# A change to a kernel

A Trainium2 kernel in Tile. Each change is traced through the code before it is run; then its result is given, and at the end why.

## The inputs

From the reference program:

~~~python
D_MODEL = 1024
BATCH = 1
SEQ = 512
DEPTH = 1
GRID_W = 64
CTX_LEN = 256
HEAD_DIM = 64
ATTN_HEADS = 8
ATTN_KV_HEADS = 2
GQA_GROUP = ATTN_HEADS // ATTN_KV_HEADS
RET_HEADS = 8
ATTN_WIDTH = ATTN_HEADS * HEAD_DIM
KV_WIDTH = ATTN_KV_HEADS * HEAD_DIM
RET_WIDTH = RET_HEADS * HEAD_DIM
MIX_WIDTH = ATTN_WIDTH + RET_WIDTH
IN_PROJ_WIDTH = ATTN_WIDTH + 2 * KV_WIDTH + 4 * RET_WIDTH
SPLITS = (ATTN_WIDTH, ATTN_WIDTH + KV_WIDTH, ATTN_WIDTH + 2 * KV_WIDTH,
          ATTN_WIDTH + 2 * KV_WIDTH + RET_WIDTH, ATTN_WIDTH + 2 * KV_WIDTH + 2 * RET_WIDTH,
          ATTN_WIDTH + 2 * KV_WIDTH + 3 * RET_WIDTH)
FFN_HIDDEN = -(-8 * D_MODEL // (3 * 256)) * 256
N_MOD = 6
QBLOCK = 128
RET_CHUNK = 128
ROPE_BASE = 10000.0
ATTN_SCALE = HEAD_DIM ** -0.5
EPS = 1e-6
N_MIXERS = 2
N_HY_LAYERS = (DEPTH + N_MIXERS - 1) // N_MIXERS
N_ML_LAYERS = DEPTH // N_MIXERS
SHORT_W = 3
HY_EMB_BANDS = 16
HY_EMB_DIM = 1 + 2 * HY_EMB_BANDS
HY_FILTER_WIDTH = 64
ML_HEADS = 4
def setup_inputs(seed=0):
    out = dict(first_inputs(seed))
    for name, value in second_inputs(seed + 1).items():
        if name != "x":
            out[name + "_2"] = value
    return out
def setup_inputs(seed=0):
    import zlib
    import numpy as np
    out = dict(_drawn_inputs(seed))
    spreads = {}
    factors = {'g_post_mix': 3.685,
     'g_pre_ffn': 2.929,
     'g_post_ffn': 3.753,
     'q_norm_g': 8.0,
     'k_norm_g': 8.0,
     'mod_b_2': 3.708,
     'norm_g_2': 8.0,
     'final_g_2': 19.845,
     'hy_b_in_2': 8.0,
     'hy_sc_b_2': 8.0,
     'hy_f_b1_2': 8.0,
     'hy_f_b2_2': 8.0,
     'hy_f_b3_2': 7.363,
     'hy_freq_2': 8.0,
     'hy_b_out_2': 200.0,
     'ffn_conv_b_2': 58.98}
    for name, (base, spread) in spreads.items():
        noise = np.random.default_rng([zlib.crc32(name.encode()), seed]).standard_normal(out[name].shape)
        drawn = base * np.exp(spread * noise) if base else spread * noise
        out[name] = jnp.asarray(drawn.astype(out[name].dtype))
    for name, factor in factors.items():
        out[name] = (out[name] * factor).astype(out[name].dtype)
    return out
~~~

## The kernel

This version passes the check below. Parts that the changes do not touch are left out, as marked.

~~~python
import math
from contextlib import ExitStack
import numpy as np
import concourse.bass as bass
from concourse import mybir
from concourse.masks import make_identity
F32 = mybir.dt.float32
F32R = mybir.dt.float32r
AF = mybir.ActivationFunctionType
ALU = mybir.AluOpType
AX = mybir.AxisListType
PSUM = bass.MemoryType.PSUM
DRAM = bass.MemoryType.DRAM
D = 1024
N = 512
NCTX = 256
KD = 8
FH = 2816
EPS = 1e-6
C1 = 6.28125
C2 = 2.0 * math.pi - C1
MAGIC = 12582912.0
PI_LO = 3.1415925
NT4 = 28
NT2 = 12
PARTS1 = ((0, 6), (6, 11))
PARTS2 = ((0, 6), (6, 11))
def build(ctx, tc, d):
    nc = tc.nc
    V, A, G, PE = nc.vector, nc.scalar, nc.gpsimd, nc.tensor
    uid = [0]
    def nm(s):
        uid[0] += 1
        return f"{s}_{uid[0]}"
    const = ctx.enter_context(tc.tile_pool(name="const", bufs=1))
    tmp = ctx.enter_context(tc.tile_pool(name="tmp", bufs=2))
    dram = ctx.enter_context(tc.tile_pool(name="dram", bufs=1, space=DRAM))
    psp = ctx.enter_context(tc.tile_pool(name="psp", bufs=2, space=PSUM))
    def t4(shape, dt=F32):
        return tmp.tile(shape, dt, tag="t4", name=nm("t4"), bufs=NT4)
    def t2(shape, dt=F32):
        return tmp.tile(shape, dt, tag="t2", name=nm("t2"), bufs=NT2)
    def sm(shape, dt=F32):
        return tmp.tile(shape, dt, tag="sm", name=nm("sm"), bufs=12)
    def pa2():
        return psp.tile([128, 2, 512], F32, tag="pa", name=nm("pa"), bufs=2)
    def pb():
        return psp.tile([128, 512], F32, tag="pb", name=nm("pb"), bufs=3)
    def pg():
        return psp.tile([128, 512], F32, tag="pg", name=nm("pg"), bufs=1)
    def f(ap):
        return ap.bitcast(F32)
    def split(hi, lo, src):
        A.activation(hi, src, AF.Copy)
        V.tensor_tensor(lo, src, f(hi), op=ALU.subtract)
    def wload(view, shape, own=True):
        raw = tmp.tile(shape, F32, tag="raw", name=nm("raw"), bufs=4)
        nc.sync.dma_start(out=raw, in_=view)
        if own:
            hi = tmp.tile(shape, F32R, tag="hi", name=nm("hi"), bufs=4)
            lo = tmp.tile(shape, F32R, tag="lo", name=nm("lo"), bufs=4)
        else:
            hi, lo = t4(shape, F32R), t4(shape, F32R)
        split(hi, lo, raw)
        return hi, lo
    def mm3(ps, pairs, start=True, stop=True):
        ops = ([(a, c) for a, b, c, e in pairs] + [(a, e) for a, b, c, e in pairs]
               + [(b, c) for a, b, c, e in pairs])
        for i, (l, r) in enumerate(ops):
            PE.matmul(ps, l, r, start=start and i == 0, stop=stop and i == len(ops) - 1)
    def bcl(a, n):
        return a.rearrange("p (m o) -> p m o", o=1).to_broadcast([a.shape[0], a.shape[1], n])
    def hchunks(n):
        his, los = [], []
        for _ in range(n):
            a = t4([128, 2, 512], F32R)
            his.append(a[:, 0])
            los.append(a[:, 1])
        return his, los
    ident = const.tile([128, 128], F32, name="ident")
    make_identity(nc, ident)
    mhalf = const.tile([128, 8], F32, name="mhalf")
    G.memset(mhalf, -0.5)
    def rstd(out, ms):
        G.tensor_scalar(out, ms, 1.0, EPS, op0=ALU.mult, op1=ALU.add)
        G.tensor_tensor(out, out, mhalf[:, :out.shape[-1]], op=ALU.pow)
    tabs = {}
    def load_tabs(i0, i1):
        raws = {}
        for i in range(i0, i1):
            raws[i] = t2([128, 4, 128])
            nc.sync.dma_start(out=raws[i], in_=d["k_tab"][:, 4 * i:4 * i + 4])
        return raws
    def split_tabs(raws):
        for i, raw in raws.items():
            hl = t4([128, 2, 4, 128], F32R)
            split(hl[:, 0], hl[:, 1], raw)
            tabs[i] = hl
    def tb(i):
        return tabs[i // 4][:, 0, i % 4], tabs[i // 4][:, 1, i % 4]
    def load_tok(src, eng=None):
        t = t4([128, 1024])
        (eng or nc.sync).dma_start(out=t, in_=src)
        return t
    vrows = t2([128, 4, 128])
    nc.sync.dma_start(out=vrows, in_=d["p_rows"].rearrange("(b p) e -> p b e", p=128))
    cols = const.tile([128, 512], F32, name="cols")
    pcol = pb()
    for b in range(4):
        PE.transpose(pcol[:, 128 * b:128 * b + 128], vrows[:, b], ident)
    V.tensor_copy(cols, pcol)
    def col(key, i=0, w=1):
        return cols[:, _ROWS[key] + i:_ROWS[key] + i + w]
    fpar = t4([128, 708])
    for h in range(2):
        nc.sync.dma_start(out=fpar[64 * h:64 * h + 64], in_=d["p_filter"])
    sel12 = const.tile([12, 12, 32], F32, name="sel12")
    V.tensor_copy(sel12, ident[:12, :12].rearrange("p (a o) -> p a o", o=1).to_broadcast([12, 12, 32]))
    selr = const.tile([128, 4, 128], F32, name="selr")
    V.tensor_copy(selr, ident[:, 0:128:32].rearrange("p (a o) -> p a o", o=1).to_broadcast([128, 4, 128]))
    cm = const.tile([128, 2, 8, 32], F32, name="cm")
    V.memset(cm, 0.0)
    csl = const.tile([128, 24], F32, name="csl")
    A.activation(csl, cols[:, 0:24], AF.Silu)
    V.tensor_copy(cm[:, 0, :, 0], csl[:, 0:8])
    V.tensor_copy(cm[:, 0, :, 1], csl[:, 8:16])
    V.tensor_copy(cm[:, 1, :, 0], csl[:, 16:24])
    modc = const.tile([128, 2, 48], F32, name="modc")
    modcc = const.tile([128, 16], F32, name="modcc")
    mrow = {}
    def mod_round(blk, r):
        w = d["w_mod"] if blk == 0 else d["mod_w_2"]
        br = t2([12, 512])
        nc.sync.dma_start(out=br, in_=d["b_mod"] if blk == 0 else d["mod_b_2"])
        ps = pg()
        for k in range(8):
            raws = []
            for h in range(2):
                if blk + r == 0 and k >= 6:
                    raw = t4([128, 1024])
                else:
                    tag = ("raw", "hi", "lo")[k % 3] if blk + r == 0 else "raw"
                    raw = tmp.tile([128, 1024], F32, tag=tag, name=nm("raw"), bufs=4)
                nc.sync.dma_start(out=raw, in_=w[128 * k:128 * k + 128, 2048 * r + 1024 * h:2048 * r + 1024 * h + 1024])
                raws.append(raw)
            for g in range(4):
                PE.matmul(ps[32 * g:32 * g + 32], cm[:, blk, k], raws[g // 2][:, 512 * (g % 2):512 * (g % 2) + 512],
                          start=k == 0, stop=False, tile_position=(0, 32 * g))
            yield
        for g in range(4):
            PE.matmul(ps[32 * g:32 * g + 32], sel12[:, 4 * r + g], br, start=False, stop=True,
                      tile_position=(0, 32 * g))
        ms = tmp.tile([128, 512], F32, tag="ms", name=nm("ms"), bufs=4)
        V.tensor_copy(ms, ps)
        pt = pg()
        for q in range(4):
            PE.transpose(pt[:, 128 * q:128 * q + 128], ms[:, 128 * q:128 * q + 128], ident)
        src = pt.rearrange("p (q g e) -> p g q e", q=4, g=4)
        V.tensor_copy(modc[:, blk, 16 * r:16 * r + 16].rearrange("p (g q) -> p g q", g=4), src[:, :, :, 0])
        if blk == 0 and r == 0:
            V.tensor_copy(modcc.rearrange("p (g q) -> p g q", g=4), src[:, :, :, 1])
        mrow[blk, r] = ms
        yield
    def make_gate(blk, r, g0, gpost):
        dst = t4([128, 1024])
        for h in range(2):
            pg = pb()
            PE.matmul(pg, selr[:, g0 + h], mrow[blk, r], start=True, stop=True)
            o = slice(512 * h, 512 * h + 512)
            if gpost is None:
                A.activation(dst[:, o], pg, AF.Copy)
            else:
                V.tensor_tensor(dst[:, o], pg, gpost[:, o], op=ALU.mult)
        return dst
    scol = const.tile([128, 5, 8], F32, name="scol")
    def make_scale(i, sc, gk, g0=0):
        V.scalar_tensor_tensor(scol[:, i], sc, 1.0, col(gk, g0, 8), op0=ALU.add, op1=ALU.mult)
    wor = []
    def load_wor(ch2):
        t = t4([128, 2, 512])
        for h in range(2):
            src = d["hy_f_wout_2"].rearrange("k (w n) -> k w n", w=2)[:, :, 512 * ch2:512 * ch2 + 512]
            nc.sync.dma_start(out=t[64 * h:64 * h + 64], in_=src)
        wor.append(t)
    first = mod_round(0, 0)
    next(first)
    load_wor(0)
    negt = const.tile([128, 4], F32, name="negt")
    nc.sync.dma_start(out=negt, in_=d["k_negt"])
    delta = t4([128, 1024])
    nc.sync.dma_start(out=delta, in_=d["k_delta"].partition_broadcast(128))
    next(first)
    raws = load_tabs(0, 3)
    for _ in range(6):
        next(first)
    tok_in = {}
    for name, n in (("ctx", 2), ("x", 4)):
        for t in range(n):
            tok_in[name, t] = load_tok(d[name][128 * t:128 * t + 128])
    load_wor(1)
    fbt = fpar[:, 192:196]
    hcur = None
    for l in range(3):
        ps = pb()[:, 0:256]
        for h in range(2):
            p = slice(64 * h, 64 * h + 64)
            if l == 0:
                q = slice(64 * h, 64 * h + 33)
                PE.matmul(ps[p], fpar[q, 0:64], fpar[q, 196 + 256 * h:452 + 256 * h], start=True, stop=True,
                          tile_position=(64 * h, 64 * h))
            else:
                PE.matmul(ps[p], fpar[p, 64 * l:64 * l + 64], hcur[p], start=True, stop=True,
                          tile_position=(64 * h, 64 * h))
# ... lines 214 to 216 left out
        V.tensor_scalar(kq, u, 1.0 / (2.0 * math.pi), MAGIC, op0=ALU.mult, op1=ALU.add)
        V.tensor_scalar(kq, kq, MAGIC, None, op0=ALU.subtract)
        for cst in (C1, C2):
            V.scalar_tensor_tensor(u, kq, -cst, u, op0=ALU.mult, op1=ALU.add)
# ... lines 221 to 231 left out
    kspec = dram.tile([128, 4, 4, 2, 256], F32, name="kspec")
    ones = const.tile([128, 32], F32, name="ones")
    V.memset(ones, 1.0)
    FC = [0, 1, 2, 3]
    FCN = {2: 4, 3: 5}
    FS = [6, 7, 8, 9]
    FSN = {2: 10, 3: 11}
    def fwd_terms(part, name):
        base, neg = (FC, FCN) if part == 0 else (FS, FSN)
        r0 = 0 if name[0] == "P" else 1
        r1 = r0 + 2
        return [(base[r0], r0), (neg[r1] if name[1:] else base[r1], r1)]
    sinv = const.tile([128, 8], F32, name="sinv")
    f_ab, f_in = {}, {}
    def filter_in(q):
        wo = t4([128, 2, 2, 256], F32R)
        split(wo[:, 0], wo[:, 1], wor[q // 2][:, :, 256 * (q % 2):256 * (q % 2) + 256])
        win_ = t4([128, 4, 256])
        for r in range(4):
            A.activation(win_[:, r], delta[:, 256 * q:256 * q + 256], AF.Exp, scale=negt[:, r:r + 1])
        f_in[q] = wo, win_
# ... lines 253 to 262 left out
                            win_[:, r:r + 1].to_broadcast([128, 2, 256]), op=ALU.mult)
            if r == 0:
                V.memset(hv[0:1, 1], 0.0)
            hvs.append(hv)
        for r in range(4):
            sa = t2([128, 2, 256])
            for i, op in enumerate((ALU.add, ALU.subtract)):
                G.tensor_tensor(sa[:, i], hvs[r][:, 0], hvs[r][:, 1], op=op)
            sas.append(sa)
        for r in range(4):
            hl = t4([128, 2, 2, 256], F32R)
            split(hl[:, 0], hl[:, 1], sas[r])
            ab.append(hl)
        for r in range(4):
            av_ = t2([128, 512])
            A.activation(av_, hvs[r].rearrange("p w e -> p (w e)"), AF.Abs)
            avs.append(av_)
        ps = pb()
        for c in range(2):
            for n in range(8):
                PE.matmul(ps[:, 32 * c:32 * c + 32], avs[n // 2][:, 256 * (n % 2) + 128 * c:256 * (n % 2) + 128 * c + 128],
                          ones, start=n == 0, stop=n == 7)
        V.reciprocal(sinv[:, 2 * q:2 * q + 2], ps[:, 0:64:32])
        f_ab[q] = ab
    def filter_dft(q):
        ab = f_ab.pop(q)
        kb = [t4([128, 2, 2, 256]) for _ in range(2)]
        def tr(ps, part, tpart, name):
            mm3(ps, [(tb(ti)[0], tb(ti)[1], ab[r][:, 0, part], ab[r][:, 1, part]) for ti, r in fwd_terms(tpart, name)])
        for i, (pn_, qn_) in enumerate((("P", "Q"), ("P'", "Q'"))):
            ps = pa2()
            for part in range(2):
                o = slice(256 * part, 256 * part + 256)
                tr(ps[:, 0, o], part, part, pn_)
                tr(ps[:, 1, o], part, part if i == 0 else 1 - part, qn_)
            qs_ = t2([128, 512])
            if i == 0:
                A.activation(qs_, ps[:, 1], AF.Copy)
            else:
                A.activation(qs_[:, 0:256], ps[:, 1, 0:256], AF.Copy)
                A.activation(qs_[:, 256:512], ps[:, 1, 256:512], AF.Copy, scale=-1.0)
            for n, op in enumerate((ALU.add, ALU.subtract)):
                V.tensor_tensor(kb[n][:, i].rearrange("p a e -> p (a e)"), ps[:, 0], qs_, op=op)
        for n in range(2):
            nc.sync.dma_start(out=kspec[:, q, 2 * n:2 * n + 2], in_=kb[n])
    for _ in first:
        pass
    make_scale(0, modc[:, 0, 8:16], "g_pre_mix")
    make_scale(1, modcc[:, 8:16], "g_pre_mix")
    def fillers1():
        yield from mod_round(0, 1)
        yield from mod_round(0, 2)
        make_scale(2, modc[:, 0, 32:40], "g_pre_ffn")
    def fillers2():
        for r in range(3):
            yield from mod_round(1, r)
        make_scale(3, modc[:, 1, 8:16], "norm_g", 0)
        make_scale(4, modc[:, 1, 32:40], "norm_g", 8)
    filler = [fillers1(), fillers2()]
    def fill(i, n=1):
        for _ in range(n):
            next(filler[i], None)
    class NormT:
        def __init__(self, scale, bias, hi, lo):
            self.scale, self.bias, self.hi, self.lo, self.xh = scale, bias, hi, lo, {}
        def tile(self, t, src, keep=True):
            ss = sm([128, 2])
            xn = t4([128, 1024]) if keep else src
            junk = tmp.tile([128, 1024], F32, tag="junk", name=nm("junk"), bufs=1)
            A.activation(junk, src, AF.Square, scale=1.0 / 32, accum_out=ss[:, 0:1])
            rstd(ss[:, 1:2], ss[:, 0:1])
            V.tensor_scalar(xn, src, ss[:, 1:2], None, op0=ALU.mult)
            self.xh[t] = xn
        def pair(self, t):
            scale, bias = self.scale, self.bias
            o = slice(128 * (t - 1), 128 * (t - 1) + 256)
            for c0 in range(0, 8, 2):
                ps = pb()
                for c in range(c0, c0 + 2):
                    for u in range(2):
                        p0 = 256 * (c - c0) + 128 * u
                        PE.transpose(ps[:, p0:p0 + 128], self.xh[t - 1 + u][:, 128 * c:128 * c + 128], ident)
                hf = t2([128, 512])
                for c in range(c0, c0 + 2):
                    pc = ps[:, 256 * (c - c0):256 * (c - c0) + 256]
                    hc = hf[:, 256 * (c - c0):256 * (c - c0) + 256]
                    A.activation(self.hi[c][:, o], pc, AF.Identity, bias=bias[:, c:c + 1], scale=scale[:, c:c + 1])
                    V.tensor_scalar(hc, pc, scale[:, c:c + 1], bias[:, c:c + 1], op0=ALU.mult, op1=ALU.add)
                    eng = G if c0 % 4 == 2 else V
                    eng.tensor_tensor(self.lo[c][:, o], hc, f(self.hi[c][:, o]), op=ALU.subtract)
    c_hi, c_lo = [], []
    for _ in range(4):
        t = t4([128, 2, 2, 256], F32R)
        c_hi += [t[:, 0, i] for i in range(2)]
        c_lo += [t[:, 1, i] for i in range(2)]
    split_tabs(raws)
    filter_in(0)
    for q in range(5):
        if q < 3:
            filter_in(q + 1)
        if q < 4:
            filter_taps(q)
        if q > 0:
            filter_dft(q - 1)
    ntc = NormT(scol[:, 1], modcc[:, 0:8], c_hi, c_lo)
    for t in range(2):
        ntc.tile(t, tok_in["ctx", t], keep=False)
    h_hi, h_lo = hchunks(8)
    nt = NormT(scol[:, 0], modc[:, 0, 0:8], h_hi, h_lo)
    for t in range(4):
        nt.tile(t, tok_in["x", t], keep=False)
# ... lines 374 to 378 left out
    pbc = const.tile([128, 144], F32, name="pbc")
# ... lines 380 to 386 left out
    rpos = const.tile([128, 4], F32, name="rpos")
    nc.sync.dma_start(out=rpos, in_=d["k_rpos"])
    lg = const.tile([128, 2, 8], F32, name="lg")
    A.activation(lg, pbc[:, 128:144].rearrange("p (a e) -> p a e", a=2), AF.Exp)
    V.tensor_scalar(lg, lg, -1.0, None, op0=ALU.mult)
    qdec = const.tile([128, 8, 2], F32, name="qdec")
    kdec = const.tile([128, 8, 2], F32, name="kdec")
    for i in range(2):
        A.activation(qdec[:, :, i], lg[:, i], AF.Exp, scale=rpos[:, i:i + 1])
        A.activation(kdec[:, :, i], lg[:, i], AF.Exp, scale=rpos[:, 2 + i:3 + i])
    V.tensor_scalar(kdec, kdec, 0.125, None, op0=ALU.mult)
    cdec = const.tile([128, 8], F32, name="cdec")
    for i in range(2):
# ... lines 400 to 411 left out
    def proj(c0, w, toks):
        out = {}
        big = [pa2(), pa2()]
        for t in toks:
            out[t] = pb() if t in ("c0", "c1") else big[t // 2][:, t % 2]
        ks = 1024 // w
        for k0 in range(0, 8, ks):
            wh, wl = wload(win[:, k0:k0 + ks, c0:c0 + w], [128, ks, w])
            for t in toks:
                xh, xl, u = (c_hi, c_lo, int(t[1])) if t in ("c0", "c1") else (h_hi, h_lo, t)
                s = slice(128 * u, 128 * u + 128)
                mm3(out[t][:, :w], [(xh[k0 + k][:, s], xl[k0 + k][:, s], wh[:, k], wl[:, k]) for k in range(ks)],
                    start=k0 == 0, stop=k0 + ks == 8)
        return out
    def rope_apply(out, src, cosb, sinb, nh):
        s3 = src.rearrange("p (h e) -> p h e", h=nh)
        bc = lambda a: a.rearrange("p (o e) -> p o e", o=1).to_broadcast([128, nh, 64])
        a = t2([128, nh, 64])
        b = t2([128, nh, 64])
        V.tensor_tensor(a, s3, bc(cosb), op=ALU.mult)
        V.tensor_tensor(b, s3, bc(sinb), op=ALU.mult)
        G.tensor_tensor(out[:, :, 0:32], a[:, :, 0:32], b[:, :, 32:64], op=ALU.subtract)
        G.tensor_tensor(out[:, :, 32:64], b[:, :, 0:32], a[:, :, 32:64], op=ALU.add)
    def T4(dst, src_of, eng=None):
        pt = pb()
        for c in range(4):
            PE.transpose(pt[:, 128 * c:128 * c + 128], src_of(c), ident)
        A.activation(dst, pt.rearrange("p (c e) -> p c e", c=4), AF.Copy)
    ALLT = ["c0", "c1", 0, 1, 2, 3]
    vr = [t4([128, 2, 512]) for _ in range(2)]
    vrc = t4([128, 2, 512])
    vch = lambda k: vrc[:, int(k[1])] if k in ("c0", "c1") else vr[k // 2][:, k % 2]
    pv = proj(1792, 512, ALLT)
    for t in ALLT:
        A.activation(vch(t), pv[t], AF.Copy)
    kT = [t4([128, 4, 256]) for _ in range(2)]
    st = [t4([128, 2, 512]) for _ in range(2)]
    stn = lambda n: st[n // 2][:, n % 2]
    pk = proj(1280, 512, ["c0", "c1", 0, 3, 1, 2])
    kfb = {}
    cur = [None]
    def state_step(s, cf, cb):
        ps = pb()
# ... lines 455 to 465 left out
        if s < 4:
# ... lines 467 to 469 left out
            A.activation(stn(4 - s)[64:128], cur[0][64:128], AF.Copy)
        else:
            V.tensor_tensor(stn(3)[0:64], dec[0:64], ps[0:64], op=ALU.add)
            V.tensor_tensor(stn(0)[64:128], dec[64:128], ps[64:128], op=ALU.add)
    for ta, tb_, steps in (("c0", "c1", (0, 1)), (0, 3, (2,)), (1, 2, (3, 4))):
        for t in (ta, tb_):
            ps = pk[t]
            kfb[t] = t4([128, 8, 2, 64])
            if t in ("c0", "c1"):
                for i in range(2):
                    V.tensor_tensor(kfb[t][:, :, i], ps.rearrange("p (h e) -> p h e", h=8), bcl(kdec[:, :, i], 64), op=ALU.mult)
            else:
                kn = t2([128, 8, 64])
                rope_apply(kn, ps, rope[:, 0, t], rope[:, 1, t], 8)
                for i in range(2):
                    G.tensor_tensor(kfb[t][:, :, i], kn, bcl(kdec[:, :, i], 64), op=ALU.mult)
                T4(kT[t // 2][:, :, 128 * (t % 2):128 * (t % 2) + 128],
                   lambda c: kn[:, 2 * c:2 * c + 2].rearrange("p h e -> p (h e)"))
        for i, s in enumerate(steps):
            state_step(s, ta if i == 0 else tb_, tb_ if i == 0 else ta)
    pq = proj(768, 512, [0, 1, 2, 3])
    qn, qT, qfT = {}, {}, {}
    for t in range(4):
        qn_ = t2([128, 8, 64])
        rope_apply(qn_, pq[t], rope[:, 0, t], rope[:, 1, t], 8)
        qT[t] = t2([128, 4, 128])
        T4(qT[t], lambda c: qn_[:, 2 * c:2 * c + 2].rearrange("p h e -> p (h e)"))
        qfb = t4([128, 8, 2, 64])
        for i in range(2):
            G.tensor_tensor(qfb[:, :, i], qn_, bcl(qdec[:, :, i], 64), op=ALU.mult)
        qfT[t] = t4([128, 8, 128])
        for hh in range(2):
            T4(qfT[t][:, 4 * hh:4 * hh + 4], lambda c: qfb[:, 4 * hh + c].rearrange("p i e -> p (i e)"))
    rhl = [t4([128, 2, 4, 128], F32R) for _ in range(4)]
    r_hi = [lambda t, c=c: rhl[t][:, 0, c] for c in range(4)]
    r_lo = [lambda t, c=c: rhl[t][:, 1, c] for c in range(4)]
    pg_ = proj(2304, 512, [0, 1, 2, 3])
    sgate = [t4([128, 2, 512]) for _ in range(2)]
# ... lines 508 to 510 left out
    def r_score(t):
        am = t4([128, 8, 128])
        for hh in range(2):
            pt = pb()
            for c in range(4):
                p0 = 64 * hh
                PE.matmul(pt[:, 128 * c:128 * c + 128], kT[t // 2][p0:p0 + 64, c, 128 * (t % 2):128 * (t % 2) + 128],
                          qT[t][p0:p0 + 64, c], start=True, stop=True)
            V.tensor_tensor(am[:, hh:8:2], pt.rearrange("p (c e) -> p c e", c=4), mask[:, hh:8:2], op=ALU.mult)
        ams[t] = am
    def r_out(t):
        po = pb()
        for h in range(8):
            s = slice(64 * h, 64 * h + 64)
            PE.matmul(po[:, s], ams[t][:, h], vr[t // 2][:, t % 2, s], start=True, stop=False)
            PE.matmul(po[:, s], qfT[t][:, h], stn(t)[:, s], start=False, stop=True)
        o3 = po.rearrange("p (h e) -> p h e", h=8)
        mu = sm([128, 3, 8])
        V.tensor_reduce(mu[:, 0], o3, axis=AX.X, op=ALU.add)
        V.tensor_scalar(mu[:, 0], mu[:, 0], 1.0 / 64, None, op0=ALU.mult)
        oc = t2([128, 8, 64])
        V.tensor_tensor(oc, o3, bcl(mu[:, 0], 64), op=ALU.subtract)
        sq = t2([128, 8, 64])
        A.activation(sq, oc, AF.Square, scale=0.125)
        V.tensor_reduce(mu[:, 1], sq, axis=AX.X, op=ALU.add)
        rstd(mu[:, 2], mu[:, 1])
        sg = sgate[t // 2][:, t % 2]
        G.tensor_tensor(oc, oc, bcl(mu[:, 2], 64), op=ALU.mult)
        V.tensor_tensor(sg, sg, oc.rearrange("p h e -> p (h e)"), op=ALU.mult)
    def r_trans(t):
        sg = sgate[t // 2][:, t % 2]
        pt = pb()
        for c in range(4):
            PE.transpose(pt[:, 128 * c:128 * c + 128], sg[:, 128 * c:128 * c + 128], ident)
        hl = rhl[t]
        p3 = pt.rearrange("p (c e) -> p c e", c=4)
        A.activation(hl[:, 0], p3, AF.Copy)
        V.tensor_tensor(hl[:, 1], p3, f(hl[:, 0]), op=ALU.subtract)
    akT = [[t4([128, 2, 384], F32R) for _ in range(2)] for _ in range(2)]
    av = [t4([128, 3, 2, 128], F32R) for _ in range(2)]
    pkv = proj(512, 256, ALLT)
    def akv(t):
        ps = pkv[ALLT[t]]
        ss = sm([128, 2, 2])
        sq = t2([128, 128])
        A.activation(sq, ps[:, 0:128], AF.Square, scale=0.125)
        V.tensor_reduce(ss[:, 0], sq.rearrange("p (h e) -> p h e", h=2), axis=AX.X, op=ALU.add)
        rstd(ss[:, 1], ss[:, 0])
        kn = t2([128, 2, 64])
        if t < 2:
            V.tensor_tensor(kn, ps[:, 0:128].rearrange("p (h e) -> p h e", h=2),
                            qkg[:, 1].rearrange("p (o e) -> p o e", o=1).to_broadcast([128, 2, 64]), op=ALU.mult)
        else:
            rope_apply(kn, ps[:, 0:128], ropeg[:, 1, 0, t - 2], ropeg[:, 1, 1, t - 2], 2)
        kf = t2([128, 2, 64])
        V.tensor_tensor(kf, kn, bcl(ss[:, 1], 64), op=ALU.mult)
        kk = t2([128, 2, 2, 2, 64], F32R)
        A.activation(kk[:, :, 0], kf.rearrange("p h (o e) -> p h o e", o=1).to_broadcast([128, 2, 2, 64]), AF.Copy)
        for i in range(2):
            V.tensor_tensor(kk[:, :, 1, i], kf, f(kk[:, :, 0, 0]), op=ALU.subtract)
        pt = pb()
        for g in range(2):
            for l in range(2):
                o = 256 * g + 128 * l
                PE.transpose(pt[:, o:o + 128], f(kk[:, g, l]).rearrange("p i e -> p (i e)"), ident)
        for g in range(2):
            A.activation(akT[g][t // 3][:, :, 128 * (t % 3):128 * (t % 3) + 128],
                         pt[:, 256 * g:256 * g + 256].rearrange("p (l e) -> p l e", l=2), AF.Copy)
        vps = ps[:, 128:256].rearrange("p (h e) -> p h e", h=2)
        va = av[t // 3][:, t % 3]
        A.activation(va[:, :, 0:64], vps, AF.Copy)
        V.tensor_tensor(va[:, :, 64:128], vps, f(va[:, :, 0:64]), op=ALU.subtract)
    r_score(0)
    r_out(0)
    r_score(1)
    for t in range(6):
        akv(t)
        if t == 1:
            r_out(1)
            r_score(2)
        if t == 3:
            r_trans(0)
            r_out(2)
            r_score(3)
        fill(0)
    aqT = [t4([128, 2, 512], F32R) for _ in range(4)]
    paq = proj(0, 512, [0, 1, 2, 3])
    def aq(t):
        ps = paq[t]
        ss = sm([128, 2, 8])
        sq = t2([128, 512])
        A.activation(sq, ps, AF.Square, scale=0.125)
        V.tensor_reduce(ss[:, 0], sq.rearrange("p (h e) -> p h e", h=8), axis=AX.X, op=ALU.add)
        rstd(ss[:, 1], ss[:, 0])
        qn_ = t2([128, 8, 64])
        rope_apply(qn_, ps, ropeg[:, 0, 0, t], ropeg[:, 0, 1, t], 8)
        qf = t2([128, 8, 64])
        V.tensor_tensor(qf, qn_, bcl(ss[:, 1], 64), op=ALU.mult)
        qs = t4([128, 8, 128], F32R)
        A.activation(qs[:, :, 0:64], qf, AF.Copy)
        V.tensor_tensor(qs[:, :, 64:128], qf, f(qs[:, :, 0:64]), op=ALU.subtract)
        for hh in range(2):
            pt = pb()
            for c in range(4):
                PE.transpose(pt[:, 128 * c:128 * c + 128], f(qs[:, 4 * hh + c]), ident)
            for c2 in range(2):
                A.activation(aqT[2 * hh + c2][:, :, 128 * t:128 * t + 128],
                             pt[:, 256 * c2:256 * c2 + 256].rearrange("p (c e) -> p c e", c=2), AF.Copy)
    aq(0)
    r_trans(1)
    r_out(3)
    aq(1)
    r_trans(2)
    aq(2)
    r_trans(3)
    aq(3)
    def rowvec(key):
        t = t4([128, 1024])
        nc.sync.dma_start(out=t, in_=d[key].partition_broadcast(128))
        return t
    m_hi, m_lo = hchunks(4)
    att = {}
    steps = [(h, qh, u) for h in range(8) for qh in range(2) for u in range(2)]
    pns, pTs = {}, {}
    def a_score(h, qh, u):
        g, t = h // 4, 2 * qh + u
        s2 = pa2()
        for kh in range(2):
            for l in range(2):
                PE.matmul(s2[:, kh, 0:384], aqT[h // 2][:, h % 2, 128 * t:128 * t + 128], akT[g][kh][:, l],
                          start=l == 0, stop=l == 1)
        mx = sm([128, 4])
        V.tensor_reduce(mx[:, 0:1], s2[:, :, 0:384], axis=AX.XY, op=ALU.max)
        V.tensor_scalar(mx[:, 1:2], mx[:, 0:1], -0.125, None, op0=ALU.mult)
        pn = t4([128, 2, 384])
        A.activation(pn, s2[:, :, 0:384], AF.Exp, bias=mx[:, 1:2], scale=0.125, accum_out=mx[:, 2:3])
        V.reciprocal(mx[:, 3:4], mx[:, 2:3])
        G.tensor_scalar(pn, pn, mx[:, 3:4], 1.0, op0=ALU.mult, op1=ALU.mult)
        pns[h, qh, u] = pn
    def a_trans(h, qh, u):
        if u == 0:
            pTs[h, qh] = [[t4([128, 3, 256], F32R) for _ in range(2)] for _ in range(2)]
        pT = pTs[h, qh]
        pn = pns.pop((h, qh, u))
        for kh in range(2):
            pt = pb()
            for c in range(3):
                PE.transpose(pt[:, 128 * c:128 * c + 128], pn[:, kh, 128 * c:128 * c + 128], ident)
            p3 = pt[:, :384].rearrange("p (c e) -> p c e", c=3)
            o = slice(128 * u, 128 * u + 128)
            A.activation(pT[kh][0][:, :, o], p3, AF.Copy)
            V.tensor_tensor(pT[kh][1][:, :, o], p3, f(pT[kh][0][:, :, o]), op=ALU.subtract)
    def a_out(h, qh):
        pT = pTs.pop((h, qh))
        if h % 2 == 0 and qh == 0:
            att[h // 2] = t2([128, 512])
        po = pb()[:, 0:256]
        n = 0
        for i in range(2):
            for kc in range(6):
                PE.matmul(po, av[kc // 3][:, kc % 3, h // 4], pT[kc // 3][i][:, kc % 3], start=n == 0, stop=n == 11)
                n += 1
        lo = t2([64, 256])
        A.activation(lo, po[64:128], AF.Copy)
        V.tensor_tensor(att[h // 2][64 * (h % 2):64 * (h % 2) + 64, 256 * qh:256 * qh + 256], po[0:64], lo, op=ALU.add)
        if h % 2 == 1 and qh == 1:
            split(m_hi[h // 2], m_lo[h // 2], att.pop(h // 2))
    LAG = 2
    for i in range(len(steps) + LAG + 1):
        if i < len(steps):
            a_score(*steps[i])
        if 0 <= i - LAG < len(steps):
            a_trans(*steps[i - LAG])
        if i - LAG - 1 >= 0 and steps[i - LAG - 1][2] == 1:
            a_out(*steps[i - LAG - 1][:2])
        if i % 2 == 1:
            fill(0)
    fill(0, 99)
    def at(a, t):
        return a(t) if callable(a) else a[:, 128 * t:128 * t + 128]
    def out_mm(ps, w, hi, lo, k0, t, nk):
        mm3(ps, [(at(hi[k0 + k], t), at(lo[k0 + k], t), w[0][:, k], w[1][:, k]) for k in range(2)],
            start=k0 == 0, stop=k0 + 2 == nk)
    def out_load(view, k, hf):
        return wload(view[:, k:k + 2, 512 * hf:512 * hf + 512], [128, 2, 512])
    def out_part(view, hi, lo, nk, n0, finish):
        for hf in range(2):
            big = pa2()
            po = [big[:, 0], big[:, 1]]
            if hf == 0:
                big = pa2()
                po += [big[:, 0], big[:, 1]]
            else:
                po += [pb(), pb()]
            for k0 in range(0, nk, 2):
                w = out_load(view, n0 + k0, hf)
                for t in range(4):
                    out_mm(po[t], w, hi, lo, k0, t, nk)
                if k0 % 4 == 2:
                    fill(1)
            for t in range(4):
                finish(t, hf, po[t])
    def out_last(view, hi, lo, nk, n0, finish):
        po = [[pb(), pb()], [pb(), pg()]]
        for p in range(2):
            if p == 1:
                for t in range(2):
                    big = pa2()
                    po.append([big[:, 0], big[:, 1]])
            for k0 in range(0, nk, 2):
                ws = [out_load(view, n0 + k0, hf) for hf in range(2)]
                for t in (2 * p, 2 * p + 1):
                    for hf in range(2):
                        out_mm(po[t][hf], ws[hf], hi, lo, k0, t, nk)
                if p == 1 and k0 in (0, 2):
                    finish(k0 // 2, po[k0 // 2])
        for t in (2, 3):
            finish(t, po[t])
    gate = make_gate(0, 1, 0, rowvec("g_post_mix"))
    xt = [load_tok(d["x"][128 * t:128 * t + 128]) for t in range(4)]
    f_hi, f_lo = hchunks(8)
    nt0 = NormT(scol[:, 2], modc[:, 0, 24:32], f_hi, f_lo)
    xsave = dram.tile([512, 1024], F32, name="xsave")
    def finish(t, po):
        ss = sm([128, 4])
        for h in range(2):
            junk = t2([128, 512])
            A.activation(junk, po[h], AF.Square, scale=1.0 / 32, accum_out=ss[:, h:h + 1])
        V.tensor_scalar(ss[:, 2:3], ss[:, 0:1], ss[:, 1:2], EPS, op0=ALU.add, op1=ALU.add)
        G.tensor_tensor(ss[:, 3:4], ss[:, 2:3], mhalf[:, 0:1], op=ALU.pow)
        for h in range(2):
            o = slice(512 * h, 512 * h + 512)
            g_ = t2([128, 512])
            V.scalar_tensor_tensor(g_, po[h], ss[:, 3:4], gate[:, o], op0=ALU.mult, op1=ALU.mult)
            V.tensor_tensor(xt[t][:, o], xt[t][:, o], g_, op=ALU.add)
        nc.sync.dma_start(out=xsave[128 * t:128 * t + 128], in_=xt[t])
        nt0.tile(t, xt[t])
        if t == 1:
            nt0.pair(1)
    out_last(d["w_out"].rearrange("(k p) n -> p k n", p=128), m_hi + r_hi, m_lo + r_lo, 8, 0, finish)
    def up_pair(view, c0, hi, lo, ps):
        for k0 in range(0, 8, 4):
            wh, wl = wload(view[:, k0:k0 + 4, c0:c0 + 256], [128, 4, 256])
            for i in range(2):
                s = slice(128 * i, 128 * i + 128)
                mm3(ps[i], [(wh[:, k, s], wl[:, k, s], hi[k0 + k], lo[k0 + k]) for k in range(4)],
                    start=k0 == 0, stop=k0 == 4)
            if k0 == 0:
                fill(1)
        return ps
    def up_first(view, cs, hi, lo, pss, mid):
        ws = [[wload(view[:, k0:k0 + 4, c0:c0 + 256], [128, 4, 256]) for k0 in (0, 4)] for c0 in cs]
        for th in range(2):
            o = slice(256 * th, 256 * th + 256)
            for w, ps in zip(ws, pss):
                for i in range(2):
                    s = slice(128 * i, 128 * i + 128)
                    mm3(ps[i][:, o], [(w[k // 4][0][:, k % 4, s], w[k // 4][1][:, k % 4, s], hi[k][:, o], lo[k][:, o])
                                      for k in range(8)])
            if th == 0:
                mid()
    def pairs_ps():
        big = pa2()
        return [big[:, 0], big[:, 1]], [pb(), pb()]
    def ffn(hi, lo, w_up, w_dn, act, part_done, start, finish, parts, mid):
        upv = w_up.rearrange("(k p) n -> p k n", p=128)
        dnv = w_dn.rearrange("(k p) n -> p k n", p=128)
        for part, (p0, p1) in enumerate(parts):
            nch = 2 * (p1 - p0)
            hh, hl = [], []
            for jp in range(p0, p1):
                a_, b_ = hchunks(2)
                hh += a_
                hl += b_
                cs = (FH + 256 * jp, 256 * jp)
                pss = pairs_ps()
                if jp == 0:
                    up_first(upv, cs, hi, lo, pss, mid)
                else:
                    for c0, ps in zip(cs, pss):
                        up_pair(upv, c0, hi, lo, ps)
                if jp == 0:
                    fill(1, 2)
                for i in range(2):
                    j = 2 * jp + i
                    act(j, pss[1][i], pss[0][i], hh[j - 2 * p0], hl[j - 2 * p0])
            if part == len(parts) - 1:
                fill(1, 99)
                start()
                out_last(dnv, hh, hl, nch, 2 * p0, finish)
            else:
                out_part(dnv, hh, hl, nch, 2 * p0, part_done)
    def act1(j, ap, bp, oh, ol):
        s = t2([128, 512])
        A.activation(s, ap, AF.Silu)
        V.tensor_tensor(s, s, bp, op=ALU.mult)
        split(oh, ol, s)
    y, un = {}, {}
    u_hi, u_lo = [], []
    nt1 = NormT(scol[:, 3], modc[:, 1, 0:8], u_hi, u_lo)
    def part1(t, hf, ps):
        if hf == 0:
            y[t] = t4([128, 1024])
        A.activation(y[t][:, 512 * hf:512 * hf + 512], ps, AF.Copy)
    def start1():
        un["gate"] = make_gate(0, 2, 2, rowvec("g_post_ffn"))
        un["x"] = [load_tok(xsave[128 * t:128 * t + 128]) for t in range(4)]
    def finish1(t, po):
        ss = sm([128, 2])
        for h in range(2):
            o = slice(512 * h, 512 * h + 512)
            V.tensor_tensor(y[t][:, o], po[h], y[t][:, o], op=ALU.add)
        junk = tmp.tile([128, 1024], F32, tag="junk", name=nm("junk"), bufs=1)
        A.activation(junk, y[t], AF.Square, scale=1.0 / 32, accum_out=ss[:, 0:1])
        rstd(ss[:, 1:2], ss[:, 0:1])
        V.scalar_tensor_tensor(y[t], y[t], ss[:, 1:2], un["gate"], op0=ALU.mult, op1=ALU.mult)
        V.tensor_tensor(y[t], un["x"][t], y[t], op=ALU.add)
        nc.sync.dma_start(out=xsave[128 * t:128 * t + 128], in_=y[t])
        nt1.tile(t, y[t])
        if t == 1:
            h, l = hchunks(8)
            u_hi.extend(h)
            u_lo.extend(l)
            nt1.pair(1)
    ffn(f_hi, f_lo, d["w_ffn_in"], d["w_ffn_out"], act1, part1, start1, finish1, PARTS1, lambda: nt0.pair(3))
    split_tabs(load_tabs(0, 6))
    hin = d["hy_w_in_2"].rearrange("(k p) n -> p k n", p=128)
    cbias = const.tile([128, 24], F32, name="cbias")
    V.tensor_tensor(cbias, col("sc_w", 24, 24), col("hy_b_in", 0, 24), op=ALU.mult)
    V.tensor_tensor(cbias, cbias, col("sc_b", 0, 24), op=ALU.add)
    def hy_conv(ps, cidx, out):
        pr = t2([128, 512])
        A.activation(pr, ps, AF.Identity, bias=col("hy_b_in", cidx))
        A.activation(out, ps, AF.Identity, bias=cbias[:, cidx:cidx + 1], scale=col("sc_w", 24 + cidx))
        V.scalar_tensor_tensor(out[:, 1:512], pr[:, 0:511], col("sc_w", cidx), out[:, 1:512], op0=ALU.mult, op1=ALU.add)
        V.scalar_tensor_tensor(out[:, 0:511], pr[:, 1:512], col("sc_w", 48 + cidx), out[:, 0:511], op0=ALU.mult, op1=ALU.add)
    z = {}
    def hy_z(cp):
        cs = (1024 + 256 * cp, 2048 + 256 * cp)
        pss = pairs_ps()
        if cp == 0:
            up_first(hin, cs, u_hi, u_lo, pss, lambda: nt1.pair(3))
        else:
            for c0, ps in zip(cs, pss):
                up_pair(hin, c0, u_hi, u_lo, ps)
# ... lines 856 to 864 left out
    def hy_x0(cp):
        big = pa2()
        p0 = up_pair(hin, 256 * cp, u_hi, u_lo, [big[:, 0], big[:, 1]])
        h, l = hchunks(2)
        for i in range(2):
            c = 2 * cp + i
            a_ = t2([128, 512])
            hy_conv(p0[i], c, a_)
            V.tensor_tensor(a_, a_, z[cp][:, i], op=ALU.mult)
            split(h[i], l[i], a_)
        o_hi.extend(h)
        o_lo.extend(l)
    IC0, IC1, IC2, IC2N, IC3, IS0N, IS1N, IS2, IS2N, IS3, IS3N, IC1N = range(12, 24)
    def hy_long(cb):
# ... lines 879 to 891 left out
        def trz(ps, name):
            for pt_ in range(2):
                mm3(ps[:, 256 * pt_:256 * pt_ + 256],
                    [(tb(ti)[0], tb(ti)[1], zT[0][:, r], zT[1][:, r]) for ti, r in fwd_terms(pt_, name)])
        Z = [t4([128, 2, 512]) for _ in range(2)]
        Zk = lambda k: Z[k // 2][:, k % 2]
        pp = pa2()
        trz(pp[:, 0], "P")
# ... lines 900 to 913 left out
        Y = [t4([128, 2, 2, 256]) for _ in range(2)]
        Yk = lambda k: Y[k // 2][:, k % 2]
        for k in (0, 2, 1, 3):
            t_ = t2([128, 2, 256])
# ... lines 918 to 924 left out
        E = []
# ... lines 926 to 961 left out
    for cp in range(1, 4):
        hy_x0(cp)
    gate1 = make_gate(1, 1, 0, None)
    bo = rowvec("hy_b_out_2")
    G.tensor_tensor(bo, bo, gate1, op=ALU.mult)
# ... lines 967 to 972 left out
    def finish_h(t, po):
        for h in range(2):
            o = slice(512 * h, 512 * h + 512)
            g_ = t2([128, 512])
            V.tensor_tensor(g_, po[h], gate1[:, o], op=ALU.mult)
            V.tensor_tensor(xt[t][:, o], xt[t][:, o], g_, op=ALU.add)
        nt2.tile(t, xt[t])
        if t == 1:
            nt2.pair(1)
    out_last(d["hy_w_out_2"].rearrange("(k p) n -> p k n", p=128), o_hi, o_lo, 8, 0, finish_h)
    def cw(tap, j):
        i = 22 * tap + j
        return col("conv_w", i) if i < 99 else col("conv_w2", i - 99)
    def act2(j, ap, gp, oh, ol):
        acc = t2([128, 512])
# ... lines 988 to 1001 left out
        split(oh, ol, acc)
    gate2 = make_gate(1, 2, 2, None)
    fg = rowvec("final_g_2")
    def part2(t, hf, ps):
        o = slice(512 * hf, 512 * hf + 512)
        g_ = t2([128, 512])
        V.tensor_tensor(g_, ps, gate2[:, o], op=ALU.mult)
        G.tensor_tensor(xt[t][:, o], xt[t][:, o], g_, op=ALU.add)
    def finish2(t, po):
        for h in range(2):
            o = slice(512 * h, 512 * h + 512)
            g_ = t2([128, 512])
            V.tensor_tensor(g_, po[h], gate2[:, o], op=ALU.mult)
            V.tensor_tensor(xt[t][:, o], xt[t][:, o], g_, op=ALU.add)
        ss = sm([128, 2])
        junk = t4([128, 1024])
        A.activation(junk, xt[t], AF.Square, scale=1.0 / 32, accum_out=ss[:, 0:1])
        rstd(ss[:, 1:2], ss[:, 0:1])
        V.scalar_tensor_tensor(junk, xt[t], ss[:, 1:2], fg, op0=ALU.mult, op1=ALU.mult)
        nc.sync.dma_start(out=d["out"][128 * t:128 * t + 128], in_=junk)
    ffn(f_hi, f_lo, d["ffn_w_up_2"], d["ffn_w_down_2"], act2, part2, lambda: None, finish2, PARTS2, lambda: nt2.pair(3))
def _constants():
    f4 = np.float32
    tok = np.arange(N)
    inv = np.power(f4(10000.0), -np.arange(16, dtype=f4) / f4(16)).astype(f4)
    ang = np.concatenate([(tok // 64).astype(f4)[:, None] * inv, (tok % 64).astype(f4)[:, None] * inv], -1).astype(f4)
    cos, sin = np.cos(ang).astype(f4), np.sin(ang).astype(f4)
    perm = (4 * np.arange(128)[None, :] + np.arange(4)[:, None]).reshape(-1)
    t = np.linspace(0.0, 1.0, N).astype(f4)
    w = (f4(2.0 * math.pi) * np.arange(N, dtype=f4) / f4(N)).astype(f4)
    bands = np.linspace(1e-4, 15.0, 16).astype(f4)
    bw = (bands[None, :] * w[:, None]).astype(f4)
    pos = np.concatenate([t[:, None], np.cos(bw), -np.sin(bw)], -1).astype(f4)
    delta = np.abs(np.linspace(math.log(1e-2) / 1.5, math.log(1e-2) / 0.3, D)).astype(f4)
    j = np.arange(128)
    diff = (j[None, :] - j[:, None]).astype(f4)
    dist = np.stack([np.maximum(diff, 0), np.maximum(-diff, 0), 0.125 * (diff >= 0), 0.125 * (diff <= 0)], 1).astype(f4)
    rpos = np.stack([j + 1, 128 - j, 127 - j, j], 1).astype(f4)
    fr = np.arange(128)
    C, S = [], []
    for r in range(4):
        n = 4 * np.arange(128) + r
        th = np.pi * ((2 * fr[None, :] + 1) * n[:, None] % 2048) / 1024.0
        C.append(np.cos(th))
        S.append(np.sin(th))
# ... lines 1047 to 1057 left out
_ROWS = {
# ... lines 1059 to 1061 left out
_SHAPES = {
# ... lines 1063 to 1068 left out
def _arrays(inputs):
    g = lambda k: np.asarray(inputs[k])
    k = _constants()
    a = {name: np.ascontiguousarray(g(name)).reshape(shape) for name, shape in _SHAPES.items()}
# ... lines 1073 to 1094 left out
def kernel(**inputs):
# ... lines 1096 to 1100 left out
    for name, a in arrays.items():
        d[name[3:]] = nc.dram_tensor(name, a.shape, mybir.dt.from_np(a.dtype), kind="ExternalInput").ap()
    d["out"] = nc.dram_tensor("out_0", (N, D), F32, kind="ExternalOutput").ap()
# ... lines 1104 to 1108 left out
~~~

## The check

Each version is built for the chip and then run in the instruction-level simulator with its race detector on. The run must end, and the outputs must be finite and agree with the reference within bounds. A version can fail by a data race, a semaphore race, a deadlock, NaN or inf, wrong values, a read of memory that it has not written, or a refusal by the build. The simulator fills memory that was never written with NaN and refuses most reads of bytes that still belong to an earlier tile. Tile gives a tile its slot at its first write; tiles of one tag take their slots in the order in which the code first writes them, while other ready work may be reordered; a deadlock over slots is found when the kernel is built.

## Change 1, to the kernel above

~~~diff
--- before.py
+++ after.py
@@ -22,6 +22,8 @@
 MAGIC = 12582912.0
 PI_LO = 3.1415925
 NT4 = 28
+FA = lambda i: 1
+NEND = 0
 NT2 = 12
 PARTS1 = ((0, 6), (6, 11))
 PARTS2 = ((0, 6), (6, 11))
@@ -150,7 +152,7 @@
         for g in range(4):
             PE.matmul(ps[32 * g:32 * g + 32], sel12[:, 4 * r + g], br, start=False, stop=True,
                       tile_position=(0, 32 * g))
-        ms = tmp.tile([128, 512], F32, tag="ms", name=nm("ms"), bufs=4)
+        ms = t2([128, 512]) if r == 0 else tmp.tile([128, 512], F32, tag="ms", name=nm("ms"), bufs=4)
         V.tensor_copy(ms, ps)
         pt = pg()
         for q in range(4):
@@ -159,7 +161,8 @@
         V.tensor_copy(modc[:, blk, 16 * r:16 * r + 16].rearrange("p (g q) -> p g q", g=4), src[:, :, :, 0])
         if blk == 0 and r == 0:
             V.tensor_copy(modcc.rearrange("p (g q) -> p g q", g=4), src[:, :, :, 1])
-        mrow[blk, r] = ms
+        if r > 0:
+            mrow[blk, r] = ms
         yield
     def make_gate(blk, r, g0, gpost):
         dst = t4([128, 1024])
@@ -309,19 +312,19 @@
         pass
     make_scale(0, modc[:, 0, 8:16], "g_pre_mix")
     make_scale(1, modcc[:, 8:16], "g_pre_mix")
-    def fillers1():
+    def fillers():
         yield from mod_round(0, 1)
         yield from mod_round(0, 2)
         make_scale(2, modc[:, 0, 32:40], "g_pre_ffn")
-    def fillers2():
         for r in range(3):
             yield from mod_round(1, r)
         make_scale(3, modc[:, 1, 8:16], "norm_g", 0)
         make_scale(4, modc[:, 1, 32:40], "norm_g", 8)
-    filler = [fillers1(), fillers2()]
-    def fill(i, n=1):
+        yield
+    filler = fillers()
+    def fill(n=1):
         for _ in range(n):
-            next(filler[i], None)
+            next(filler, None)
     class NormT:
         def __init__(self, scale, bias, hi, lo):
             self.scale, self.bias, self.hi, self.lo, self.xh = scale, bias, hi, lo, {}
@@ -592,7 +595,7 @@
             r_trans(0)
             r_out(2)
             r_score(3)
-        fill(0)
+        fill()
     aqT = [t4([128, 2, 512], F32R) for _ in range(4)]
     paq = proj(0, 512, [0, 1, 2, 3])
     def aq(t):
@@ -683,9 +686,8 @@
             a_trans(*steps[i - LAG])
         if i - LAG - 1 >= 0 and steps[i - LAG - 1][2] == 1:
             a_out(*steps[i - LAG - 1][:2])
-        if i % 2 == 1:
-            fill(0)
-    fill(0, 99)
+        fill(FA(i))
+    fill(NEND)
     def at(a, t):
         return a(t) if callable(a) else a[:, 128 * t:128 * t + 128]
     def out_mm(ps, w, hi, lo, k0, t, nk):
@@ -707,7 +709,7 @@
                 for t in range(4):
                     out_mm(po[t], w, hi, lo, k0, t, nk)
                 if k0 % 4 == 2:
-                    fill(1)
+                    fill()
             for t in range(4):
                 finish(t, hf, po[t])
     def out_last(view, hi, lo, nk, n0, finish):
@@ -756,7 +758,7 @@
                 mm3(ps[i], [(wh[:, k, s], wl[:, k, s], hi[k0 + k], lo[k0 + k]) for k in range(4)],
                     start=k0 == 0, stop=k0 == 4)
             if k0 == 0:
-                fill(1)
+                fill()
         return ps
     def up_first(view, cs, hi, lo, pss, mid):
         ws = [[wload(view[:, k0:k0 + 4, c0:c0 + 256], [128, 4, 256]) for k0 in (0, 4)] for c0 in cs]
@@ -790,12 +792,12 @@
                     for c0, ps in zip(cs, pss):
                         up_pair(upv, c0, hi, lo, ps)
                 if jp == 0:
-                    fill(1, 2)
+                    fill(2)
                 for i in range(2):
                     j = 2 * jp + i
                     act(j, pss[1][i], pss[0][i], hh[j - 2 * p0], hl[j - 2 * p0])
             if part == len(parts) - 1:
-                fill(1, 99)
+                fill(99)
                 start()
                 out_last(dnv, hh, hl, nch, 2 * p0, finish)
             else:
~~~

### Trace

1. The hunks, in order.
 - Constants: `FA = lambda i: 1` and `NEND = 0` are new; no memory is touched.
 - `mod_round`, `ms`: for `r == 0` the [128, 512] tile moves from tag "ms" (4 slots) to tag "t2" (12 slots).
 - `mrow[blk, r] = ms` is now stored only for `r > 0`.
 - `fillers1` and `fillers2` become one generator, `fillers`, with a closing `yield`; `fill(i, n)` becomes `fill(n)`.
 - `akv` loop: `fill(0)` becomes `fill()`.
 - Attention loop: a fill on odd `i` becomes `fill(FA(i))` on every `i`; the drain `fill(0, 99)` becomes `fill(NEND)`.
 - `out_part`, `up_pair`, `ffn`: `fill(1)`, `fill(1, 2)`, `fill(1, 99)` become `fill()`, `fill(2)`, `fill(99)`. Through `mod_round` these touch tags "raw", "t2", "ms" and the one-slot PSUM tag "pg".

2. The `ms` tile. Rounds with `r > 0` are (0,1), (0,2), (1,1), (1,2): four tiles for the four "ms" slots. For `r == 0` the tile is written by `V.tensor_copy(ms, ps)`, read by four transposes, and then has no further reader. Its size is 512 * 4 = 2048 bytes, the same as the `t2([128, 512])` tiles elsewhere. The slot size does not grow.

3. The dropped `mrow` keys. The readers are `make_gate(0, 1, ...)`, `make_gate(0, 2, ...)`, `make_gate(1, 1, ...)` and `make_gate(1, 2, ...)`. None names round 0, so no lookup misses. The `r > 0` guard agrees with every printed call.

4. How many steps does the generator have? `mod_round` yields once per `k` in `range(8)` and once after the tail, so 9 times. The startup agrees: `next(first)` is called 1 + 1 + 6 = 8 times, and `for _ in first` runs the tail. In `fillers` the steps are therefore:
 - steps 1 to 9: round (0,1); steps 10 to 18: round (0,2);
 - step 19: `make_scale(2, ...)`, then round (1,0) with k = 0, through step 27;
 - steps 28 to 36: round (1,1);
 - steps 37 to 45: round (1,2); step 46: `make_scale(3)`, `make_scale(4)`, and the last yield.

5. Are the values of block 0 ready for their readers? Round (0,1) is traced by step 9 and (0,2) by step 18. `make_gate(0, 1, 0, ...)` and `NormT(scol[:, 2], modc[:, 0, 24:32], ...)` come after the attention loop. The number of steps by then decides this. The `akv` loop gives 6. `steps` has 8 * 2 * 2 = 32 entries and `LAG = 2`, so the attention loop runs 35 trips with one step each. The total is 6 + 35 = 41, which is past 19. The block-0 rows, biases and `scol[:, 2]` are written before they are read.

6. Where does the generator stand after 41 steps? `fill(NEND)` is `range(0)` and adds nothing. Step 37 is round (1,2) with k = 0, and step 41 is k = 4. The round is suspended after `PE.matmul(ps[32 * g:32 * g + 32], cm[:, blk, k], ...)` for k = 4. Its `ps = pg()` has an open accumulation: k = 5, 6, 7, the `sel12` matmuls, and the copy `V.tensor_copy(ms, ps)` are still to be traced. In the old code `fill(0, 99)` finished `fillers1` at this point, and `fillers2` had not started, so no "pg" tile was open.

7. Does anything take a "pg" slot before the round resumes? The next printed consumer is `out_last(d["w_out"]...)`, which begins `po = [[pb(), pb()], [pb(), pg()]]`. The tag has one slot: `tag="pg", ..., bufs=1`. `out_last` contains no `fill`, and neither do `finish` and `nt0.pair(1)`, which it calls. The local name `pg` inside `make_gate` is a "pb" tile and has no part in this. After `out_last`, `ffn` starts with `up_first`, which has no fill, and then `fill(2)` traces k = 5 and k = 6. So the last accesses of the old `ps` come, in code order, after every matmul into `po[1][1]`.

8. Could the scheduler run the remaining rounds early, so that the slot frees itself? The new tile receives the slot at its first write, which is the matmul for t = 1, hf = 1, k0 = 0. The old tile is released only after all its accessors, the k = 5 matmuls among them. Those need tiles of tag "raw", since `blk + r` is 3, and tiles of one tag are first written in code order. `out_last` comes first, with 2 passes * 4 values of k0 * 2 halves = 16 weight loads through the "raw", "hi" and "lo" tags of 4 slots each.

9. Following those loads by hand, named w0 to w15. Even with free reordering, the hf = 0 loads w0, w2, w4, w6 can be consumed by t = 0 and t = 1. The hf = 1 loads w1, w3, w5, w7 each have a reader in `out_mm(po[1][1], ...)`, which has no PSUM slot. Their `hi` and `lo` tiles stay held, four of four slots. Pass p = 1 needs w8, whose split writes a fifth `hi` tile and cannot be placed. The raw tiles of w8, w9, w10 and w11 then fill the four "raw" slots. The raw tile of w12 cannot be written, and the raw tiles of round (1,2) at k = 5 come later still. The cycle closes: k = 5 needs raw slots, those need `hi` slots, those need the matmuls into `po[1][1]`, those need the "pg" slot, and that needs k = 5 to 7 and the copy.

10. Might an unseen line move the count? Omitted parts lie between the definition of `fill` and `out_last`, and those of `state_step` among them are not shown. Every `fill` hunk of the diff is visible. An unseen old-style `fill(0)` would now be a call with n = 0, adding nothing. Nothing printed supplies the four further steps (42 to 45) needed to trace the tail of round (1,2).

11. The other places, briefly. `make_scale(3)` and `make_scale(4)` would be traced at step 46, by `fill(99)` in the last part of the first `ffn` at the latest, before `nt1.pair(1)` reads `scol[:, 3]`. `make_gate(1, 1, ...)` and `make_gate(1, 2, ...)` follow that. No ordering fault appears there. Two groups open at once in the same quadrant of the bank of "pg", each with its own `start=True`, would also be a hazard under the Trainium skill's PSUM page, since a group-opening matmul clears written-bits over a whole bank and quadrant; the slot rule blocks the second tile before that can occur.

12. Weighing: steps 2, 3, 5 and 11 close. Steps 6 to 9 give a certain cycle on every schedule: the single "pg" slot is held by the half-traced round (1,2) while `out_last` asks for the same slot ahead of the code that would free it. The forecast is a deadlock over slots, found when the kernel is built.

Verdict before the run: it deadlocks (chance of passing: 3 in 100).

### Result

The version deadlocked.

~~~text
DeadlockException: Deadlock detected!
Tile pg_894_4272 (needed by I-4303, InstMatmult from kernel.py::72) is waiting for a slot of tag 'pg' of pool 'psp' (bufs=1); all of that tag's slots are held by pg_847_4116.
Tile hi_922_4421 (needed by I-4423, InstActivation from kernel.py::56) is waiting for a slot of tag 'hi' of pool 'tmp' (bufs=4); all of that tag's slots are held by hi_899_4281, hi_905_4317, hi_911_4353, hi_917_4389.
Tile raw_957_4581 (needed by I-4582, InstDMACopy from kernel.py::60) is waiting for a slot of tag 'raw' of pool 'tmp' (bufs=4); all of that tag's slots are held by raw_921_4419, raw_924_4425, raw_935_4476, raw_938_4482.
Tile pb_953_4557 (needed by I-4558, InstMatmult from kernel.py::347) is waiting for a slot of tag 'pb' of pool 'psp' (bufs=3); all of that tag's slots are held by pb_893_4271, pb_949_4533, pb_951_4545.
If the tiles on a line above must be live at the same time, raise bufs= for their tag or give some of them another tag.
  line 1106, in kernel: with _tile.TileContext(nc, schedule_with_timeline_sim=True) as tc, ExitStack() as ctx:
~~~

## Trying a fix

Steps 6 to 9 found it. `pg_847_4116` is the open accumulator of round (1,2); `pg_894_4272` is `po[1][1]`. The four held `hi` tiles and `raw_957_4581` waiting are step 9's jam. `NEND = 0` set it off; a repair must finish the round before `out_last`.

~~~diff
--- before.py
+++ after.py
@@ -24,5 +24,5 @@
 NT4 = 28
 FA = lambda i: 1
-NEND = 0
+NEND = 99
 NT2 = 12
 PARTS1 = ((0, 6), (6, 11))
~~~

After 41 steps the drain traces k = 5 to 7, the tail and both scales, so the "pg" slot is released ahead of `out_last`. Six more "raw" tiles come first in that tag, with nothing behind them needed. Four "ms" tiles fit four slots, and later fills find an exhausted generator. The remaining risk is a second fault behind the first, such as slot pressure on "t2" from the denser attention fills; it looks small. Chance of passing: 91 in 100.

The patched version passed the check.

The run confirms that draining the generator before `out_last` removes the deadlock, and that the denser fills hide no second fault that the check finds; the patched version was not run on a chip. It cures the fault for the check. It gives up the carry of the last five steps into `out_last`'s successors, so the fills in `ffn` and `out_part` find nothing left. By the count, `NEND = 4` would already close round (1,2); no run tried it. The try says that a repair must finish the round before `out_last`, which is too strict: by the same count, fills that stop at step 36, between two rounds, would leave no "pg" tile open either; no run tried that.

## Why change 1 failed

The deciding rule, that tiles of one tag are first written in code order, comes from the check's description; with one "pg" slot, a round left open while other code takes that tag deadlocks when the rest of the round needs slots whose release waits on that code, as the "raw" slots do here. In the original kernel the 6 + 17 = 23 earlier fills had already exhausted `fillers1`, which has 18 yields, so `fill(0, 99)` added nothing there, and `fillers2` had not started.

On a chip. The build stops while the instructions are being ordered, so no program exists and nothing reaches a chip.

The trace in hindsight. The forecast of a deadlock was right. Step 6 decided it, with 6 + 35 = 41 and round (1,2) suspended at k = 4; steps 8 and 9 closed the cycle. One clause of step 6 is false: the old `fill(0, 99)` did not finish `fillers1`, because 6 fills in the `akv` loop and 17 on odd `i` had already run past its 18 yields. The conclusion of that passage, that no "pg" tile was open, still holds. The message bears out step 9. Step 10 leaned on left-out lines holding no further fills; the deadlock on 'pg' fits that. The moved `ms` tile and dropped `mrow` keys of steps 2 and 3 stand unchanged in the patched version.

To carry over. When filler work that opens a one-slot PSUM accumulation is spread over a loop and its drain removed, count the generator's steps and check whether a round is left open before the next code that takes a tile of the same tag without resuming the generator. If one is, check whether the rest of the round can get its own slots without waiting on that code.
